# A change to a kernel

A Trainium2 kernel in raw Bass. Each change is traced through the code before it is run; then its result is given, and at the end why.

## The inputs

From the reference program:

~~~python
D_MODEL = 1024
BATCH = 1
SEQ = 1024
DEPTH = 1
DEC_BATCH = 8
DEC_SEQ = 1
PAST_LEN = 4096
PAGE_SIZE = 128
ATTN_WIDTH = D_MODEL // 2
POOL_WIDTH = D_MODEL - ATTN_WIDTH
N_HEADS = 8
HEAD_DIM = ATTN_WIDTH // N_HEADS
POOL_WINDOWS = (2, 4, 8, 16)
N_POOL_GROUPS = len(POOL_WINDOWS)
POOL_GROUP_DIM = POOL_WIDTH // N_POOL_GROUPS
POOL_STATE_LEN = max(POOL_WINDOWS) - 1
D_FF = -(-8 * D_MODEL // 768) * 256
IN_COLS = 3 * ATTN_WIDTH + N_HEADS + POOL_WIDTH
QBLOCK = 128
DEEPNORM_ALPHA = (2.0 * DEPTH) ** 0.25
DEEPNORM_BETA = (8.0 * DEPTH) ** -0.25
LN_EPS = 1e-5
NEG_INF = -1e30
kernel_name = "hymba_fox_poolformer_deepnorm_step"
~~~

The reference program's inputs, by name, type and shape:

~~~text
x_prompt: float32 [1, 1024, 1024]
x_sample: float32 [8, 1, 1024]
cache_k: float32 [1, 320, 128, 8, 64]
cache_v: float32 [1, 320, 128, 8, 64]
cache_logf: float32 [1, 320, 128, 8]
state_pool: float32 [1, 8, 15, 512]
page_table: int32 [8, 32]
w_in: float32 [1, 1024, 2056]
b_f: float32 [1, 8]
w_pool: float32 [1, 4, 128, 128]
pool_scale: float32 [1, 512]
w_o: float32 [1, 1024, 1024]
ln1_g: float32 [1, 1024]
ln1_b: float32 [1, 1024]
w_gate: float32 [1, 1024, 2816]
w_up: float32 [1, 1024, 2816]
w_down: float32 [1, 2816, 1024]
ln2_g: float32 [1, 1024]
ln2_b: float32 [1, 1024]
~~~

## The kernel

This version passes the check below. Parts that the changes do not touch are left out, as marked.

~~~python
from contextlib import ExitStack
import numpy as np
import concourse.bass as bass
from concourse import mybir
F32 = mybir.dt.float32
F32R = mybir.dt.float32r
I32 = mybir.dt.int32
U32 = mybir.dt.uint32
ALU = mybir.AluOpType
ACT = mybir.ActivationFunctionType
AX = mybir.AxisListType
P = 128
D = 1024
KC = D // P
ROWS = 1024
RT = ROWS // P
# ... lines 17 to 20 left out
PAIRS = H // 2
STEPS = 2 * RT
GROUPS = 4
STATE = 15
NPAGE = 32
CH = 4
NCH = NPAGE // CH
# ... lines 28 to 34 stand in the diff
DFF = 2816
FT = DFF // P
SCALE = HD ** -0.5
# ... lines 38 to 41 left out
NWT = 3 * PAIRS + GROUPS
WS = 3
# ... lines 44 to 51 left out
SLOTS = PAIRS * STEPS
def product_steps():
    share = [RT + 4 - s % RT for s in range(STEPS) for _ in range(2)]
    chunks, last = {}, {}
    for p in range(PAIRS):
        positions = range(3 * p + 3, 3 * p + 6) if p + 1 < PAIRS else range(3 * PAIRS, NWT)
        steps = [(n, m, k) for n in positions for m in range(3) for k in range(KC)]
        at = 0
        for c in range(2 * STEPS):
# ... lines 61 to 64 left out
            at = to
    return chunks, last
CHUNKS, LASTSLOT = product_steps()
ENTRY = {n + WS: x for n, x in LASTSLOT.items() if n + WS < NWT}
# ... lines 69 to 103 left out
ESLOTS = [x for x in range(8, 48) if x % STEPS not in (0, 1, 11, 12, 13)]
EMUL = tuple(ESLOTS[n * len(ESLOTS) // EARLY] for n in range(EARLY))
# ... lines 106 to 150 left out
def numbered(names):
    return {name: n for n, name in enumerate(names)}
def build(nc, t):
    ctx = ExitStack()
    with ctx:
        def sb(name, shape, dt=F32):
            return ctx.enter_context(nc.sbuf_tensor(name, shape, dt))
        def sem(name):
# ... lines 159 to 168 stand in the diff
        AR = sb("AR", [P, 10 * D + 16])
        ident = sb("ident_sb", [P, P])
# ... lines 171 to 207 left out
        PSM = ctx.enter_context(nc.psum_tensor("PSM", [P, 8, HALF], F32))
# ... lines 209 to 212 left out
        S = PSM[:, 0:2, :].rearrange("p a n -> p (a n)")
# ... lines 214 to 219 left out
        def output_weights(m):
# ... lines 221 to 223 left out
            else:
                part = (WH, WL) if m in (0, 3) else (R2, R2)
                at = 2 * (m in (1, 4))
# ... lines 227 to 240 left out
        TB = PSM[:, 4:6, :].rearrange("p a n -> p (a n)")
# ... lines 242 to 244 left out
        sc = SC[:].rearrange("p t h -> p (t h)")
        xs_raw, wf_raw = sc[:, 2 * KC * NB:3 * KC * NB], sc[:, 3 * KC * NB:]
# ... lines 247 to 260 stand in the diff
        LF, LS = ACC[:, 0:2, :], ACC[:, 2:4, :]
        GT = ACC[:, 0:2, :]
# ... lines 263 to 269 stand in the diff
        UN = WR[0:STATE, 2, AW:D]
        PROD = WR[32:32 + NB, 2, AW:D]
        XR = AR[:, 4 * D:8 * D].rearrange("p (i n) -> p i n", i=HRT)
        WP = QB[:].rearrange("p (g n) -> p g n", g=GROUPS)
        STT = WR[0:NB * STATE, 2, 0:AW]
# ... lines 275 to 306 left out
        def slots():
            return [(x, *divmod(x, STEPS)) for x in range(SLOTS + 2)]
        order, torder = ["F"], ["F", ("kn", 0)]
# ... lines 310 to 322 stand in the diff
        def raw_slot(e):
            return e % WS if e < KC + 2 * WS else 0
        def raw_count(e):
            return 16 * sum(raw_slot(n) == raw_slot(e) for n in range(e + 1))
        def x_entered(k):
            return 1 if k == 0 else k + 2
        xswf_ld, small_ld, raw_ld = sem("xswf_ld"), sem("small_ld"), [sem(f"raw_ld{n}") for n in range(WS)]
        consts, cons_hi = sem("consts"), sem("cons_hi")
        small_hi, small_lo = sem("small_hi"), sem("small_lo")
        ent_hi, ent_lo = sem("ent_hi"), sem("ent_lo")
        s_full, s_free, pt_full, pt_free, o_full, o_free = (
            sem(n) for n in ("s_full", "s_free", "pt_full", "pt_free", "o_full", "o_free"))
        tb_full, tb_free = sem("tb_full"), sem("tb_free")
        ob_full, ob_free = sem("ob_full"), sem("ob_free")
# ... lines 337 to 341 left out
        suf_scan, conv_hi, conv_lo = sem("suf_scan"), sem("conv_hi"), sem("conv_lo")
        kn_st, vn_st, e_done, inv_done = sem("kn_st"), sem("vn_st"), sem("e_done"), sem("inv_done")
        pt_hi, vn_kept, home_done = sem("pt_hi"), sem("vn_kept"), sem("home_done")
# ... lines 345 to 352 left out
        ffn_ld = [sem(f"ffn_ld{n}") for n in range(WS)]
# ... lines 354 to 358 left out
        ke_ld = [sem(f"ke_ld{n}") for n in range(KE)]
        qw_ld = [sem("qw_ld0"), sem("qw_ld1")]
        qw_used, q_st, sc_st, sc_ld = (sem(n) for n in ("qw_used", "q_st", "sc_st", "sc_ld"))
        v_ld = [sem("v_ld0"), sem("v_ld1")]
        k_mul, k_red, v_used, bank6_zero = sem("k_mul"), sem("k_red"), sem("v_used"), sem("bank6_zero")
        m_max, m_t, m_dg, m_b, m_sub, m_exp, m_sum, den_full, den_inv = (
            sem("m_" + n) for n in ("max", "t", "dg", "b", "sub", "exp", "sum", "den", "inv"))
# ... lines 366 to 369 left out
        e_ld, e_cs, e_gs, e_g1, e_sum, e_var, e_sd, e_rs, e_x1, e_t, e_xt, e_vec_ld = (
            sem("e_" + n) for n in ("ld", "cs", "gs", "g1", "sum", "var", "sd", "rs", "x1", "t", "xt", "vec_ld"))
# ... lines 372 to 374 left out
        def _(sp):
# ... lines 376 to 384 left out
            def entry(e):
                if e >= WS:
                    before = max(n for n in range(e) if raw_slot(n) == raw_slot(e))
                    sp.wait_ge(ent_lo, before + 1)
# ... lines 389 to 392 left out
                sp.dma_start(WR[:, raw_slot(e), :], src).then_inc(raw_ld[raw_slot(e)], 16)
            def row_bias(p, hh):
                sp.dma_start(NF[hh], negF_d[2 * p + hh:2 * p + hh + 1, :].to_broadcast([P, ROWS])).then_inc(nf_ld[hh], 16)
# ... lines 396 to 404 left out
            def query_weights(p):
                if p == 0:
                    sp.wait_ge(ent_lo, KC + WS + 1)
                elif p == 1:
                    sp.wait_ge(ent_lo, KC + 2 * WS)
                elif p == 2:
# ... lines 411 to 417 stand in the diff
                else:
                    pages(n, KE_SLOTS, n, t["cache_k"], ke_ld)
            def early_scores(b):
                sp.wait_ge(k_red, NKP * (b + 1))
                sp.dma_start(SC_d[b].rearrange("p (t h) -> p t h", h=H), EARLY_SCORES[b % 2]).then_inc(sc_st, 16)
            def queries(b):
                if b >= 1:
                    sp.wait_ge(k_mul, NKP * b)
                sp.dma_start(QB[:], q_d[b:b + 1, :].to_broadcast([P, AW])).then_inc(qb_ld, 16)
            for e in range(WS, KC + 2 * WS):
                entry(e)
            sp.wait_ge(negF_st, 16)
            for hh in range(2):
                row_bias(0, hh)
            query_weights(0)
            entry(KC + 2 * WS)
# ... lines 434 to 437 left out
            query_weights(2)
            query_weights(3)
# ... lines 440 to 451 stand in the diff
                    if ENTRY[n - 1] + 2 == x:
                        entry(KC + n)
# ... lines 454 to 459 left out
                for n in range(KE, EARLY):
# ... lines 461 to 466 left out
                if x == ERED[-1] + 1:
                    early_scores(NE - 1)
                    sp.wait_ge(k_mul, EARLY)
                    sp.dma_start(WP, t["w_pool"]).then_inc(mix_ld, 16)
            def output_load_raw(m):
                if m >= 1:
                    sp.wait_ge(wo_lo, m)
                sp.dma_start(WR[:, 0:2, :].rearrange("p a n -> p (a n)"), t["w_o4"][OCHUNK[m]]).then_inc(wo_ld, 16)
            def keys(n):
                if n >= KS:
                    pages(EARLY + n, KR, n % KS, t["cache_k"], k_ld, k_red, EARLY + n - KS + 1)
                else:
                    pages(EARLY + n, KR, n, t["cache_k"], k_ld)
            def weight_tile(e):
                kind, f, _ = WORDER[e]
                if e >= WS:
                    sp.wait_ge(ffn_lo, e - WS + 1)
# ... lines 484 to 489 stand in the diff
            sp.wait_ge(s_free, U["s", SLOTS - 1] + 1)
            for i in range(HRT):
                if i == 2:
                    sp.wait_ge(ob_full, O["pv", SLOTS - 1] + 1)
                sp.dma_start(XR[:, i, :], t["x"][i * P:(i + 1) * P, :]).then_inc(xr_ld, 16)
            sp.wait_ge(ob_full, O["pv", SLOTS - 1] + 1)
            output_load_raw(2)
            sp.wait_ge(sn_st, 16 * 3)
            sp.wait_ge(ob_free, O["sw"] + 1)
            sp.wait_ge(tb_free, T["un"] + 1)
# ... lines 500 to 510 left out
            for i in range(HRT, RT):
                sp.dma_start(ACC[:, i, :], t["x"][i * P:(i + 1) * P, :]).then_inc(x_ld, 16)
# ... lines 513 to 527 left out
            def stream_tile(n):
                if n < 2:
                    sp.wait_ge(k_red, NB * NKP)
# ... lines 531 to 592 left out
            for i in range(RT - 2):
                sp.wait_ge(n2_b, i + 1)
                sp.dma_start(t["y_p"][i * P:(i + 1) * P, :], ACC[:, i, :]).then_inc(y_st, 16)
# ... lines 596 to 606 left out
            sp.wait_ge(kn_st, 16 * PAIRS)
            sp.wait_ge(vn_st, 16 * PAIRS)
        @block.gpsimd
        def _(pool):
# ... lines 611 to 626 left out
            pool.wait_ge(ob_free, O["ft"] + 1)
            pool.dma_start(t["f_p"].rearrange("(i p) h -> p i h", p=P), f_rows).then_inc(misc_st, 16)
            pool.dma_start(t["f_s"], f_new[:]).then_inc(misc_st, 16)
            def multiply(n):
                b, c = divmod(n, NKP)
                if n < EARLY:
                    pool.wait_ge(ke_ld[n % KE], 16 * KP * (n // KE + 1))
                    keys = KE_SLOTS[n % KE]
                else:
                    m = n - EARLY
                    pool.wait_ge(k_ld[m % KS], 16 * KP * (m // KS + 1))
                    keys = KR[m % KS]
                if c == 0:
                    pool.wait_ge(qb_ld, 16 * (b + 1))
# ... lines 641 to 646 stand in the diff
                pool.wait_ge(ent_lo, e)
                hi, lo = WH[:, tile_slot(n), :], WL[:, tile_slot(n), :]
                pool.tensor_tensor(lo, WR[:, raw_slot(e), :], hi.bitcast(F32), ALU.subtract).then_inc(ent_lo, 1)
            for x, p, s in slots():
                if x == 6:
# ... lines 652 to 668 stand in the diff
            pool.wait_ge(pads, 2)
            for g in reversed(range(GROUPS)):
                n = NWT - 1 - g
# ... lines 672 to 674 left out
                u = ACC[:, GROUPS + g, :]
                pool.tensor_copy(UT[:, g, 0:STATE], u[:, ROWS - STATE:]).then_inc(u_tail, 1)
                at = WIN_AT[0]
# ... lines 678 to 685 left out
            pool.wait_ge(tb_free, T["un"] + 1)
            pool.dma_start(t["p_p"], UN).then_inc(misc_st, 16)
            pool.wait_ge(tb_free, T["sn", 1] + 1)
# ... lines 689 to 692 left out
            def rest(e):
# ... lines 694 to 696 left out
                pool.tensor_tensor(lo, WR[:, raw_weight(e), :], hi.bitcast(F32), ALU.subtract).then_inc(ffn_lo, 1)
# ... lines 698 to 710 left out
            for i in range(RT - 1):
# ... lines 712 to 715 left out
                pool.tensor_tensor(ACC[:, i, cols], ACC[:, i, cols], LB2[:, cols], ALU.add).then_inc(n2_b, 1)
        @block.scalar
        def _(act):
            def entry_hi(e):
                act.wait_ge(raw_ld[raw_slot(e)], raw_count(e))
                if e == 1 or e > KC:
                    n = 0 if e == 1 else e - KC
                    if n >= WS:
                        act.wait_ge(pt_full, 3 * (n - WS) + 3)
# ... lines 725 to 727 left out
                act.copy(dst, WR[:, raw_slot(e), :]).then_inc(ent_hi, 1)
            def keep(n, m):
# ... lines 730 to 732 left out
                elif 3 <= n < 3 * PAIRS:
                    kind, p = n % 3, n // 3
                    if kind == 0:
# ... lines 736 to 753 stand in the diff
                    act.copy(SST[:, TILES[n], :], third(n, m)[:, LASTW:])
                    act.copy(raw_product(n, m), third(n, m)[:, 0:LASTW]).then_inc(pt_free, 1)
            def query_hi(p, hh):
                a = slice(64 * hh, 64 * hh + 64)
                act.wait_ge(pt_free, 9 * p + 3)
                if p >= 1:
                    act.wait_ge(s_full, U["s", STEPS * (p - 1) + RT * hh + RT - 1] + 1)
                act.copy(R2[a, 3 * hh, :], QX[a, :]).then_inc(conv_hi, 1)
            def key_hi(p, hh, n):
                a, b = slice(64 * hh, 64 * hh + 64), slice(64 - 64 * hh, 128 - 64 * hh)
                act.wait_ge(pt_free, 9 * p + 6)
                if p >= 1:
                    act.wait_ge(s_full, U["s", STEPS * (p - 1) + RT * hh + RT - 1] + 1)
                act.copy(R2[(a, b)[n], 3 * hh + 1, :], KX[p % 2][a, :]).then_inc(conv_hi, 1)
            def store_rows(kind, p):
                if kind == "kn":
                    act.wait_ge(tb_free, T["kn", p] + 1)
                else:
                    act.wait_ge(vn_kept, p + 1)
                src, dst, stored = (KN, t["k_p"], kn_st) if kind == "kn" else (VN, t["v_p"], vn_st)
                act.dma_start(dst[:, p * P:(p + 1) * P].rearrange("(i q) n -> q i n", q=P),
                              src.rearrange("q (i n) -> q i n", i=RT)).then_inc(stored, 16)
# ... lines 776 to 789 stand in the diff
                act.wait_ge(ob_free, O["pv", STEPS * p + STEPS - 1] + 1)
                act.wait_ge(g_st, 16 * NB)
                act.copy(ACC[:, p, :], HOME[p]).then_inc(home_done, 1)
            def output_hi(m):
                act.wait_ge(wo_ld, 16 * (m + 1))
                if m == 0:
                    act.wait_ge(pt_full, 3 * (NWT - 1))
# ... lines 797 to 802 stand in the diff
                act.copy(hi, WR[:, 0:2, :]).then_inc(wo_hi, 1)
            def cat_rows_hi(half, k):
                act.wait_ge(pt_full, 3 * NWT)
                if k == 0:
                    act.wait_ge(home_done, 1)
                elif k < PAIRS:
                    act.wait_ge(ob_free, O["pv", STEPS * k + STEPS - 1] + 1)
# ... lines 810 to 812 left out
                act.copy(XH[:, k, hc], ACC[:, k, hc]).then_inc(cat_hi, 1)
            act.wait_ge(xswf_ld, 32)
            act.copy(XH[:, :, ROWS:], xs_raw.rearrange("p (k n) -> p k n", k=KC)).then_inc(small_hi, 1)
            act.copy(wfH[:].rearrange("p k n -> p (k n)"), wf_raw).then_inc(small_hi, 1)
# ... lines 817 to 821 left out
            act.copy(identR[:], ident[:]).then_inc(cons_hi, 1)
            act.copy(causalR[:], causal).then_inc(cons_hi, 1)
# ... lines 824 to 841 left out
            entry_hi(KC + WS + 1)
            entry_hi(KC + WS + 2)
            for x, p, s in slots():
                if x < SLOTS:
                    w = (x % RT + 1) * P
                    act.wait_ge(s_free, U["s", x] + 1)
# ... lines 848 to 854 stand in the diff
                if s == 3 and p < PAIRS:
                    store_rows("vn", p)
                if s == 11 and p + 1 < PAIRS:
                    key_rows(p + 1)
                if x < SLOTS:
                    for n, m, k in CHUNKS[p, 2 * s]:
                        if k == KC - 1:
                            keep(n, m)
                v = x - 1
# ... lines 864 to 872 stand in the diff
                            keep(n, m)
                if s == 10 and p + 1 < PAIRS:
# ... lines 875 to 893 left out
            def tile_hi(e):
                kind, f, _ = WORDER[e]
                act.wait_ge(ffn_ld[raw_weight(e)], 16 * (e // WS + 1))
# ... lines 897 to 906 left out
                act.copy(weight_slot(kind, f)[0], WR[:, raw_weight(e), :]).then_inc(ffn_hi, 1)
# ... lines 908 to 910 left out
            def rows_hi(v):
                act.wait_ge(tb_full, T["x1", v] + 1)
                act.copy(XH[:, :, v * P:(v + 1) * P], TB.rearrange("p (k n) -> p k n", k=KC)).then_inc(x1_hi, 1)
            def rows_alpha(v):
                act.wait_ge(x1_hi, v + 1)
                act.mul(ACC[:, v, :], ACC[:, v, :], ALPHA).then_inc(n1_alpha, 1)
# ... lines 917 to 1017 left out
        def _(pe):
# ... lines 1019 to 1052 left out
            for k in range(KC):
# ... lines 1054 to 1059 left out
                for at, (a, b) in enumerate(((0, 0), (1, 0), (0, 1))):
                    if k == 0 and at == 2:
                        pe.wait_ge(small_lo, 2)
                        pe.wait_ge(ent_lo, 1)
                    for m in range(3):
                        ins = pe.matmul(fbank[m], w[a][:, k, :], x[b][:, k, m * TH:(m + 1) * TH],
                                        start=(k == 0 and at == 0), stop=(k == KC - 1 and at == 2))
                        if k == KC - 1 and at == 2 and m >= 1:
                            ins.then_inc((s_full, tb_full)[m - 1], 1)
# ... lines 1069 to 1077 left out
            pe.transpose(ob[0:NB, RT * H:(RT + 1) * H], fz[:, ROWS:FRW], ident[0:H, 0:H]).then_inc(ob_full, 1)
            claim_tb(T["kn", 0])
            pe.wait_ge(pt_free, 6)
            turn(lambda i: KX[0][:, i * P:(i + 1) * P]).then_inc(tb_full, 1)
            pe.wait_ge(cons_hi, 2)
            def scores(x, p, s):
                hh, i = s // RT, s % RT
                if i == 0:
                    pe.wait_ge(conv_hi, 6 * p + 3 * hh + 3)
                    pe.wait_ge(conv_lo, 6 * p + 3 * hh + 3)
# ... lines 1088 to 1098 left out
            def weighted_values(v):
                p, at = divmod(v, STEPS)
                hh, i = at // RT, at % RT
                claim_ob(O["pv", v])
                pe.wait_ge(inv_done, v + 1)
                pe.transpose(OB[0:HD, 2 * P:3 * P], rinv[:, i, hh:hh + 1].to_broadcast([P, HD]), ident[:])
                pe.wait_ge(tb_free, T["t", v] + 1)
# ... lines 1106 to 1112 stand in the diff
                ps, at = claim(U["w", g]), window(g)
                pe.wait_ge(mix_ld, 16 * 3)
                for half in range(2):
                    hc = slice(half * HALF, (half + 1) * HALF)
                    ins = pe.matmul(ps[:, hc], WP[:, g, :], AR[:, at + half * HALF:at + (half + 1) * HALF],
                                    start=True, stop=True)
                ins.then_inc(s_full, 1)
            def sample_queries(m):
                ob = claim_ob(O["q", m])
                for p in (2 * m, 2 * m + 1):
# ... lines 1123 to 1135 stand in the diff
                    pe.wait_ge(suf_scan, 2)
                    ob = claim_ob(O["c"])
                    for m in range(2):
                        ins = pe.matmul(ob[:, m * H:(m + 1) * H], cum, suftot[:, m, :], start=True, stop=True)
                    ins.then_inc(ob_full, 1)
                if x in (4, 5):
# ... lines 1142 to 1148 stand in the diff
                if s == 11 and p + 1 < PAIRS:
                    claim_tb(T["kn", p + 1])
                    pe.wait_ge(pt_free, 9 * p + 15)
                    turn(lambda i: KX[(p + 1) % 2][:, i * P:(i + 1) * P]).then_inc(tb_full, 1)
                if x < SLOTS:
# ... lines 1154 to 1156 left out
                if 0 <= v < SLOTS:
                    claim_tb(T["t", v])
                    pe.wait_ge(e_done, v + 1)
                    turn(lambda i: L[v % 2][:, i * P:(i + 1) * P], n=v % RT + 1).then_inc(tb_full, 1)
                if x in MIXSLOT:
                    mixer(MIXSLOT[x])
# ... lines 1163 to 1168 stand in the diff
                for j in range(8):
                    ins = pe.transpose(TB[0:NB, j * P:(j + 1) * P], SST[:, 8 * m + j, :], ident[:])
                ins.then_inc(tb_full, 1)
            turn_sample(0)
            turn_sample(1)
            ob = claim_ob(O["sp"])
# ... lines 1175 to 1177 left out
            ins.then_inc(ob_full, 1)
# ... lines 1179 to 1182 left out
            ins.then_inc(tb_full, 1)
            mixer(0)
            def sample_mixer():
# ... lines 1186 to 1189 left out
                ins.then_inc(ob_full, 1)
            def rows_turn(v):
                claim_tb(T["x1", v])
                pe.wait_ge(n1_b, v + 1)
                turn(lambda k: ACC[:, v, k * P:(k + 1) * P]).then_inc(tb_full, 1)
# ... lines 1195 to 1404 left out
        def _(dve):
            link = Chain(dve, dve_chain)
            def entry_lo(e):
                dve.wait_ge(ent_hi, e + 1)
                if e == 1 or e > KC:
                    n = 0 if e == 1 else e - KC
                    hi, lo = WH[:, tile_slot(n), :], WL[:, tile_slot(n), :]
# ... lines 1412 to 1426 stand in the diff
                dve.wait_ge(k_mul, n + 1)
                if n < EARLY:
                    if c == 0 and b >= 2:
                        dve.wait_ge(sc_st, 16 * (b - 1))
                    keys, out = KE_SLOTS[n % KE], EARLY_SCORES[b % 2]
                else:
                    if n == EARLY:
# ... lines 1434 to 1437 left out
                dve.tensor_reduce(out[:, c * KP:(c + 1) * KP, :].rearrange("p j h -> p (j h)"),
                                  keys.rearrange("p (a n) -> p a n", n=HD), AX.X, ALU.add).then_inc(k_red, 1)
            def mixer_input(g):
                at = window(g)
# ... lines 1442 to 1446 left out
                dve.scalar_tensor_tensor(out=win[:, 16:], in0=win[:, 16:], scalar=0.5 ** (g + 1), in1=u[:, 16:],
                                         op0=ALU.mult, op1=ALU.subtract).then_inc(d_done, 1)
            def mixer_output(g):
                dve.wait_ge(s_full, U["w", g] + 1)
                dve.wait_ge(u_tail, GROUPS - g)
                dve.tensor_scalar(ACC[:, GROUPS + g, :], S, psc[:, g:g + 1], None, ALU.mult).then_inc(s_free, 1)
# ... lines 1453 to 1465 left out
            def keep_sample(m):
                dve.wait_ge(tb_full, T["sn", m] + 1)
                dve.tensor_copy(SN[:, m * D:(m + 1) * D], TB[0:NB, :]).then_inc(tb_free, 1)
            dve.wait_ge(small_hi, 2)
            dve.tensor_tensor(wfL[:].rearrange("p k n -> p (k n)"), wf_raw,
                              wfH[:].rearrange("p k n -> p (k n)").bitcast(F32), ALU.subtract).then_inc(small_lo, 1)
            dve.tensor_tensor(XL[:, :, ROWS:], xs_raw.rearrange("p (k n) -> p k n", k=KC), XH[:, :, ROWS:].bitcast(F32),
                              ALU.subtract).then_inc(small_lo, 1)
            entry_lo(0)
            dve.wait_ge(raw_ld[1], 16)
            dve.tensor_copy(WH[:, tile_slot(0), :], WR[:, 1, :]).then_inc(ent_hi, 1)
# ... lines 1477 to 1481 left out
            dve.wait_ge(tb_full, T["F"] + 1)
            for m, bank in enumerate((0, 1, 4)):
                ins = dve.tensor_scalar(fz[:, m * TH:(m + 1) * TH], PSM[0:H, bank, 0:TH], bfc[:], None, ALU.add)
                ins.then_inc(tb_free if m == 2 else s_free if m == 1 else dve_chain, 1)
            link.n += 1
            dve.wait_ge(dve_chain, link.n)
            dve.wait_ge(s_free, 1)
            dve.wait_ge(tb_free, 1)
# ... lines 1490 to 1496 stand in the diff
            link(dve.tensor_tensor(fa, fa, fnf, ALU.add))
            link(dve.tensor_single_scalar(fz, fz, 0.0, ALU.min))
            dve.tensor_tensor(fz, fz, fa, ALU.subtract).then_inc(f_done, 1)
# ... lines 1500 to 1514 stand in the diff
                q, r = divmod(v, STEPS)
                hh, i = r // RT, r % RT
                rows, dims = slice(i * P, (i + 1) * P), slice(64 * hh, 64 * hh + HD)
                dve.wait_ge(ob_full, O["pv", v] + 1)
                if v == 0:
                    dve.wait_ge(conv_lo, 6)
# ... lines 1521 to 1528 stand in the diff
                dve.tensor_tensor(out, out, OB[0:HD, 2 * P:3 * P], ALU.mult).then_inc(ob_free, 1)
            for x, p, s in slots():
                if x < SLOTS:
                    hh, i = s // RT, s % RT
                    w = (i + 1) * P
                    dve.wait_ge(s_full, U["s", x] + 1)
                    if i == 0:
                        dve.wait_ge(nf_ld[hh], 16 * (p + 1))
                    if x >= 2:
# ... lines 1538 to 1554 stand in the diff
                if x in (3, 5):
                    m = (x - 3) // 2
                    dve.wait_ge(ob_full, O["q", m] + 1)
                    dve.tensor_copy(QB[0:NB, 2 * m * P:(2 * m + 2) * P], OB[0:NB, 0:2 * P]).then_inc(ob_free, 1)
                if x == 2:
                    dve.wait_ge(suf_scan, 2)
                    dve.wait_ge(ob_full, O["c"] + 1)
                    for m in range(2):
                        ls = LS[:, m, :].rearrange("p (h k) -> p h k", h=H)
                        tot = OB[:, m * H:(m + 1) * H].rearrange("p (h o) -> p h o", o=1).to_broadcast([P, H, P])
                        ins = dve.tensor_tensor(ls, tot, ls, ALU.subtract)
                    ins.then_inc(ob_free, 1)
                if x in (4, 5):
                    m = x - 4
# ... lines 1569 to 1575 stand in the diff
                                      parts[:, :, 0, :].bitcast(F32), ALU.subtract).then_inc(tb_free, 1)
                v = x - 1
                if 0 <= v < SLOTS:
# ... lines 1579 to 1586 stand in the diff
                    if ERED[n] == x and EMUL.index(EMUL[n]) != n:
                        reduce_keys(n)
                if x in MIXSLOT:
# ... lines 1590 to 1594 left out
                    dve.tensor_copy(suftot[:, x, :], LS[:, x, :].rearrange("p (h k) -> p h k", h=H)[:, :, P - 1]
                                    ).then_inc(suf_scan, 1)
                if x + 1 in MIXSLOT:
# ... lines 1598 to 1603 stand in the diff
                cols = slice(c * OCW, (c + 1) * OCW)
                dve.scalar_tensor_tensor(out=ACC[:, i, cols], in0=(XR if i < HRT else ACC)[:, i, cols], scalar=ALPHA,
# ... lines 1606 to 1631 left out
            def rows_lo(v):
                cols = slice(v * P, (v + 1) * P)
                dve.wait_ge(x1_hi, v + 1)
                dve.tensor_tensor(XL[:, :, cols], TB.rearrange("p (k n) -> p k n", k=KC),
                                  XH[:, :, cols].bitcast(F32), ALU.subtract).then_inc(tb_free, 1)
            def row_maximum(b):
# ... lines 1638 to 1640 left out
                else:
                    dve.wait_ge(k_red, b * NKP + NKP)
# ... lines 1643 to 1969 left out
        "w_in": tiles(pair_order, P), "wf": chunked(wf).reshape(P, -1), "bf": arr["b_f"].reshape(H, 1),
# ... lines 1971 to 1998 left out
~~~

## The check

Each version is built for the chip and then run in the instruction-level simulator with its race detector on. The run must end, and the outputs must be finite and agree with the reference within bounds. A version can fail by a data race, a semaphore race, a deadlock, NaN or inf, wrong values, a read of memory that it has not written, or a refusal by the build. The simulator fills memory that was never written with NaN and refuses most reads of bytes that still belong to an earlier tile.

## Change 1, to the kernel above

~~~diff
--- before.py
+++ after.py
@@ -28,7 +28,7 @@
 KP = 2
 NKP = NPAGE // KP
 KS = 3
-KE = 3
+KE = 2
 NE = 2
 EARLY = NE * NKP
 POOL_PAGES = 320
@@ -159,10 +159,14 @@
             return ctx.enter_context(nc.semaphore(name))
         XH = sb("XH", [P, KC, XW], F32R)
         XL = sb("XL", [P, KC, XW], F32R)
+        with nc.sbuf_tensor("SPLITW", [P, WS * D], F32R) as SPLITW:
+            pass
         WR = sb("WR", [P, WS, D])
         WH = sb("WH", [P, WS, D], F32R)
         WL = sb("WL", [P, WS, D], F32R)
         R2 = sb("R2", [P, 6, D], F32R)
+        with nc.sbuf_tensor("SPLITA", [P, RT * D], F32R) as SPLITA:
+            pass
         ACC = sb("ACC", [P, RT, D])
         with nc.sbuf_tensor("SPLIT", [P, 8 * D], F32R) as SPLIT:
             pass
@@ -247,14 +251,23 @@
         f_rows = sc[:, 3 * KC * NB:].rearrange("p (i h) -> p i h", h=H)
         PD, PND = PDN[:, 0], PDN[:, 1]
         L = [AR[:, n * D:(n + 1) * D] for n in (0, 1)]
-        PT = SPLIT[:, 2 * D:4 * D].rearrange("p (k a n) -> p k a n", k=RT, a=2)
+        def split_rows(v):
+            if v % 2 == 0:
+                home = SPLIT[:, 2 * D:4 * D]
+            elif v < SLOTS - STEPS:
+                home = SPLITA[:, 4 * D:6 * D]
+            elif v < SLOTS - RT:
+                home = SPLITW[:, D:3 * D]
+            else:
+                home = R2[:, 0:2, :].rearrange("p a n -> p (a n)")
+            return home.rearrange("p (k a n) -> p k a n", k=RT, a=2)
         NF = [AR[:, n * D:(n + 1) * D] for n in (4, 5)]
         VHL = SPLIT[:, 6 * D:8 * D].rearrange("p (k h a n) -> p k h a n", k=RT, h=2, a=2)
         VST = AR[:, 8 * D:9 * D]
         KN = AR[:, 9 * D:10 * D]
-        VN = ACC[:, 5, :]
+        VN = KN
         QX = ACC[:, 6, :]
-        KX = [ACC[:, 7, :], ACC[:, 4, :]]
+        KX = [ACC[:, 7, :], ACC[:, 3, :]]
         FRW = ROWS + NB
         fz, fa, fb, fnf = (AR[0:H, n * 1040:n * 1040 + FRW] for n in range(4))
         fone = AR[0:H, 4160:4160 + ROWS]
@@ -263,7 +276,7 @@
         scanmask = ACC[:, 4, :]
         cum = PR[:].rearrange("p t h -> p (t h)")[:, 0:P]
         SST = sc[:, 0:NWT * NB].rearrange("p (j b) -> p j b", b=NB)
-        KE_SLOTS = [ACC[:, 3, :], WR[:, 2, :], WR[:, 1, :]]
+        KE_SLOTS = [WR[:, 2, :], WR[:, 1, :]]
         EARLY_SCORES = [PR[:], PDN[:].rearrange("p a q n -> p (a q n)").rearrange("p (t h) -> p t h", h=H)]
         WIN_AT = (8 * D + 8, 9 * D + 16)
         SN = AR[0:NB, 2 * D:2 * D + NWT * P]
@@ -310,13 +323,13 @@
         for x, p, s in slots():
             order += [("s", x)] if x < SLOTS else []
             torder += [("g", x - 4)] if x in (4, 5) else []
-            torder += [("vn", p)] if s == 1 and p < PAIRS else []
+            torder += [("vn", p)] if s == 2 and p < PAIRS else []
             torder += [("kn", p + 1)] if s == 11 and p + 1 < PAIRS else []
             torder += [("t", x - 1)] if 1 <= x <= SLOTS else []
             order += [("w", MIXSLOT[x])] if x in MIXSLOT else []
         U = numbered(order + [("w", 0)])
         T = numbered(torder + [("sn", 0), ("sn", 1), "un"] + [("x1", i) for i in range(RT)])
-        O = numbered(["ft", ("pv", 0), "c", ("pv", 1), ("q", 0), ("pv", 2), ("pv", 3), ("q", 1)] + [("pv", x) for x in range(4, SLOTS)]
+        O = numbered(["ft", "c", ("pv", 0), ("q", 0), ("pv", 1), ("pv", 2), ("q", 1)] + [("pv", x) for x in range(3, SLOTS)]
                     + ["sp", "sw"])
         def entered(n):
             return 2 if n == 0 else KC + n + 1
@@ -411,7 +424,7 @@
                     sp.wait_ge(qw_used, 1)
                 else:
                     sp.wait_ge(ob_full, O["q", 0] + 1)
-                sp.dma_start(KE_SLOTS[1 + p % 2], t["w_in"][3 * p]).then_inc(qw_ld[p % 2], 16)
+                sp.dma_start(KE_SLOTS[p % 2], t["w_in"][3 * p]).then_inc(qw_ld[p % 2], 16)
             def early_keys(n):
                 if n >= KE:
                     pages(n, KE_SLOTS, n % KE, t["cache_k"], ke_ld, k_red, n - KE + 1)
@@ -440,12 +453,11 @@
             for x, p, s in slots():
                 if x == 6:
                     sp.wait_ge(tb_full, T["g", 1] + 1)
-                    early_keys(0)
                     sp.wait_ge(ob_free, O["q", 1] + 1)
                     sp.dma_start(q_d, QB[0:NB, :]).then_inc(q_st, 16)
                     sp.wait_ge(qw_used, 2)
+                    early_keys(0)
                     early_keys(1)
-                    early_keys(2)
                     sp.wait_ge(q_st, 16)
                     queries(0)
                 for n in range(2 * WS + 1, NWT):
@@ -484,6 +496,7 @@
                 sp.dma_start(WR[:, raw_weight(e), :], weight_source(kind, f)).then_inc(ffn_ld[raw_weight(e)], 16)
             sp.wait_ge(ent_lo, KC + NWT)
             sp.wait_ge(k_red, EARLY)
+            sp.wait_ge(ob_full, O["pv", SLOTS - RT - 1] + 1)
             output_load_raw(0)
             sp.dma_start(STT, t["state"]).then_inc(stt_ld, 16)
             output_load_raw(1)
@@ -641,6 +654,18 @@
                 keys = keys.rearrange("p (j n) -> p j n", j=KP)
                 pool.tensor_tensor(keys, keys, QB[:].rearrange("p (o n) -> p o n", o=1).to_broadcast([P, KP, AW]),
                                    ALU.mult).then_inc(k_mul, 1)
+            def query_lo(p, hh):
+                a, b = slice(64 * hh, 64 * hh + 64), slice(64 - 64 * hh, 128 - 64 * hh)
+                pool.wait_ge(conv_hi, 6 * p + 3 * hh + 1)
+                pool.tensor_tensor(R2[b, 3 * hh, :], QX[a, :], R2[a, 3 * hh, :].bitcast(F32), ALU.subtract
+                                  ).then_inc(conv_lo, 1)
+                pool.wait_ge(conv_lo, 6 * p + 3 * hh + 1)
+            def key_lo(p, hh, n):
+                a, b = slice(64 * hh, 64 * hh + 64), slice(64 - 64 * hh, 128 - 64 * hh)
+                pool.wait_ge(conv_hi, 6 * p + 3 * hh + 2)
+                pool.tensor_tensor(R2[(a, b)[n], 3 * hh + 2, :], KX[p % 2][a, :], R2[a, 3 * hh + 1, :].bitcast(F32),
+                                  ALU.subtract).then_inc(conv_lo, 1)
+                pool.wait_ge(conv_lo, 6 * p + 3 * hh + 2 + n)
             def entry_rest(n):
                 e = KC + n
                 pool.wait_ge(ent_hi, e + 1)
@@ -652,17 +677,25 @@
                     pool.wait_ge(tb_free, T["g", 1] + 1)
                     for b in range(NB):
                         pool.dma_start(G_d[b], GT[:, b // 4, (b % 4) * NPAGE * H:(b % 4 + 1) * NPAGE * H]).then_inc(g_st, 16)
-                if s == 2 and 1 <= p < PAIRS - 1:
-                    pool.wait_ge(conv_lo, 6 * p + 6)
-                if s == 14 and p + 1 < PAIRS - 1:
-                    pool.wait_ge(conv_lo, 6 * (p + 1) + 3)
+                if s in (0, 1) and 1 <= p < PAIRS or s in (11, 12, 13) and p + 1 < PAIRS:
+                    pool.wait_ge(k_mul, sum(at < x for at in EMUL))
+                    pool.wait_ge(ent_lo, KC + 2 * WS + sum(ENTRY[n] + 1 < x for n in range(2 * WS, NWT)))
+                if s == 11 and p + 1 < PAIRS:
+                    query_lo(p + 1, 0)
+                if s in (12, 13) and p + 1 < PAIRS:
+                    key_lo(p + 1, 0, s - 12)
+                if s == 0 and 1 <= p < PAIRS:
+                    query_lo(p, 1)
+                if s == 1 and 1 <= p < PAIRS:
+                    key_lo(p, 1, 0)
+                    key_lo(p, 1, 1)
                 for n in range(2 * WS, NWT):
                     if ENTRY[n] + 1 == x:
                         entry_rest(n)
                 for n in range(EARLY):
                     if EMUL[n] == x:
                         multiply(n)
-            pool.wait_ge(kn_st, 16 * PAIRS)
+            pool.wait_ge(vn_st, 16 * PAIRS)
             pool.wait_ge(tb_free, T["vn", PAIRS - 1] + 1)
             for at in WIN_AT:
                 pool.memset(AR[:, at - 8:at], 0.0).then_inc(pads, 1)
@@ -736,18 +769,18 @@
                         act.wait_ge(conv_lo, 6 * (p - 1) + 4)
                     elif kind == 2:
                         act.wait_ge(tb_full, T["vn", p - 1] + 1)
-                    elif p >= 2:
+                    elif p == 1:
+                        act.wait_ge(tb_full, T["g", 1] + 1)
+                    else:
                         act.wait_ge(conv_lo, 6 * (p - 2) + 6)
                         act.wait_ge(tb_full, T["kn", p - 2] + 1)
                         if p == 2:
                             act.wait_ge(home_done, 1)
                 elif n >= 3 * PAIRS:
                     g = TILES[n] - 3 * PAIRS
-                    if g == 0:
-                        act.wait_ge(tb_full, T["kn", PAIRS - 1] + 1)
-                    act.wait_ge(conv_lo, 6 * (PAIRS - 1) + (6 if g == 0 else 4) if g in (0, 2) else 6 * (PAIRS - 1))
-                    if g == 1:
-                        act.wait_ge(vn_st, 16 * PAIRS)
+                    act.wait_ge(conv_lo, 6 * (PAIRS - 1) + 4 * (g == 2))
+                    if g <= 1:
+                        act.wait_ge(ob_full, O["pv", SLOTS - STEPS - 1] + 1)
                 if m < 2:
                     act.copy(raw_product(n, m), third(n, m)).then_inc(pt_free, 1)
                 else:
@@ -776,14 +809,14 @@
             def key_rows(p):
                 act.wait_ge(tb_full, T["kn", p] + 1)
                 if p >= 1:
-                    act.wait_ge(kn_st, 16 * p)
+                    act.wait_ge(vn_st, 16 * p)
                 act.copy(KN, TB).then_inc(tb_free, 1)
                 store_rows("kn", p)
             def value_rows(p):
                 act.wait_ge(tb_full, T["vn", p] + 1)
                 if p >= 1:
                     act.wait_ge(ob_full, O["pv", STEPS * p - 1] + 1)
-                    act.wait_ge(vn_st, 16 * p)
+                act.wait_ge(kn_st, 16 * (p + 1))
                 act.copy(VHL.rearrange("p k h a n -> p (k h) a n")[:, :, 0, :], TB.rearrange("p (k n) -> p k n", n=HD))
                 act.copy(VN, TB).then_inc(vn_kept, 1)
             def keep_home(p):
@@ -797,6 +830,8 @@
                 elif m < 3:
                     act.wait_ge(pt_full, 3 * NWT)
                     act.wait_ge(s_full, U["s", SLOTS - 1] + 1)
+                    if m == 1:
+                        act.wait_ge(ob_full, O["pv", SLOTS - 1] + 1)
                 else:
                     act.wait_ge(o_full, OINDEX[(HRT - 1, 0) if m == 3 else (RT - 1, 1)] + 1)
                 hi = (WH[:, 0:2, :], R2[:, 0:2, :], R2[:, 4:6, :], WH[:, 0:2, :], R2[:, 0:2, :])[m]
@@ -848,7 +883,7 @@
                     act.activation(L[x % 2][:, 0:w], L[x % 2][:, 0:w], ACT.Exp, scale=-1.0,
                                    bias=negm[:, x % 2:x % 2 + 1], accum_out=rsum[:, x % 2:x % 2 + 1]
                                    ).then_inc(e_done, 1)
-                if s == 1 and p < PAIRS:
+                if s == 2 and p < PAIRS:
                     value_rows(p)
                 if s == 2 and p == 1:
                     keep_home(p - 1)
@@ -864,9 +899,11 @@
                 if 0 <= v < SLOTS:
                     n = v % RT + 1
                     act.wait_ge(tb_full, T["t", v] + 1)
-                    if v >= 1:
-                        act.wait_ge(ob_full, O["pv", v - 1] + 1)
-                    act.copy(PT[:, 0:n, 0, :], TB[:, 0:n * P].rearrange("p (k n) -> p k n", n=P)).then_inc(pt_hi, 1)
+                    if v >= 2:
+                        act.wait_ge(ob_full, O["pv", v - 2] + 1)
+                    if v == SLOTS - STEPS + 1:
+                        act.wait_ge(k_red, EARLY)
+                    act.copy(split_rows(v)[:, 0:n, 0, :], TB[:, 0:n * P].rearrange("p (k n) -> p k n", n=P)).then_inc(pt_hi, 1)
                 if x < SLOTS:
                     for n, m, k in CHUNKS[p, 2 * s + 1]:
                         if k == KC - 1:
@@ -1106,7 +1143,7 @@
                 pe.wait_ge(tb_free, T["vn", p] + 1)
                 for kt in range(i + 1):
                     ins = pe.matmul(OB[:, 0:2 * P], VHL[:, kt, hh].rearrange("p a n -> p (a n)"),
-                                    PT[:, kt].rearrange("p a n -> p (a n)"), start=(kt == 0), stop=(kt == i))
+                                    split_rows(v)[:, kt].rearrange("p a n -> p (a n)"), start=(kt == 0), stop=(kt == i))
                 ins.then_inc(ob_full, 1)
             def mixer(g):
                 pe.wait_ge(d_done, GROUPS - g)
@@ -1123,13 +1160,11 @@
                     pe.wait_ge(qw_ld[p % 2], 16 * (p // 2 + 1))
                     for k in range(KC):
                         ins = pe.matmul(ob[0:NB, (p % 2) * P:(p % 2 + 1) * P], xs_raw[:, k * NB:(k + 1) * NB],
-                                        KE_SLOTS[1 + p % 2][:, k * P:(k + 1) * P], start=(k == 0), stop=(k == KC - 1))
+                                        KE_SLOTS[p % 2][:, k * P:(k + 1) * P], start=(k == 0), stop=(k == KC - 1))
                     ins.then_inc(ob_full if p % 2 else qw_used, 1)
             for x, p, s in slots():
                 if x < SLOTS:
                     scores(x, p, s)
-                if x >= 2:
-                    weighted_values(x - 2)
                 if x in (3, 5):
                     sample_queries((x - 3) // 2)
                 if x == 2:
@@ -1142,7 +1177,7 @@
                     pe.wait_ge(ob_free, O["c"] + 1)
                     claim_tb(T["g", x - 4])
                     turn(lambda h: LS[:, x - 4, h * P:(h + 1) * P]).then_inc(tb_full, 1)
-                if s == 1 and p < PAIRS:
+                if s == 2 and p < PAIRS:
                     claim_tb(T["vn", p])
                     pe.wait_ge(pt_free, 9 * p + 9)
                     turn(lambda i: VST[:, i * P:(i + 1) * P]).then_inc(tb_full, 1)
@@ -1163,6 +1198,8 @@
                 if x < SLOTS:
                     for n, m, k in CHUNKS[p, 2 * s + 1]:
                         product_step(n, m, k)
+                if x >= 2:
+                    weighted_values(x - 2)
             def turn_sample(m):
                 pe.wait_ge(pt_free, 3 * NWT)
                 claim_tb(T["sn", m])
@@ -1412,15 +1449,15 @@
                 else:
                     hi, lo = (part[:, max(0, e - 1), 0:ROWS] for part in (XH, XL))
                 dve.tensor_tensor(lo, WR[:, raw_slot(e), :], hi.bitcast(F32), ALU.subtract).then_inc(ent_lo, 1)
-            def query_lo(p, hh):
+            def first_query_lo(hh):
                 a, b = slice(64 * hh, 64 * hh + 64), slice(64 - 64 * hh, 128 - 64 * hh)
-                dve.wait_ge(conv_hi, 6 * p + 3 * hh + 1)
+                dve.wait_ge(conv_hi, 3 * hh + 1)
                 dve.tensor_tensor(R2[b, 3 * hh, :], QX[a, :], R2[a, 3 * hh, :].bitcast(F32), ALU.subtract
                                   ).then_inc(conv_lo, 1)
-            def key_lo(p, hh, n):
+            def first_key_lo(hh, n):
                 a, b = slice(64 * hh, 64 * hh + 64), slice(64 - 64 * hh, 128 - 64 * hh)
-                dve.wait_ge(conv_hi, 6 * p + 3 * hh + 2)
-                dve.tensor_tensor(R2[(a, b)[n], 3 * hh + 2, :], KX[p % 2][a, :], R2[a, 3 * hh + 1, :].bitcast(F32),
+                dve.wait_ge(conv_hi, 3 * hh + 2)
+                dve.tensor_tensor(R2[(a, b)[n], 3 * hh + 2, :], KX[0][a, :], R2[a, 3 * hh + 1, :].bitcast(F32),
                                   ALU.subtract).then_inc(conv_lo, 1)
             def reduce_keys(n):
                 b, c = divmod(n, NKP)
@@ -1490,7 +1527,7 @@
             dve.scalar_tensor_tensor(out=fa, in0=fz, scalar=-1.0, in1=fz, op0=ALU.mult, op1=ALU.max).then_inc(f_z, 1)
             dve.wait_ge(f_t, 1)
             dve.tensor_scalar(fnf, fb, 1.0, None, ALU.add).then_inc(f_u, 1)
-            query_lo(0, 0)
+            first_query_lo(0)
             dve.wait_ge(f_l, 1)
             link(dve.tensor_scalar(fnf, fnf, -1.0, None, ALU.add))
             link(dve.tensor_tensor(fnf, fb, fnf, ALU.subtract))
@@ -1500,15 +1537,15 @@
             dve.wait_ge(f_done, 1)
             link(dve.tensor_tensor_scan(fnf[:, 0:ROWS], fone, fz[:, 0:ROWS], 0.0, ALU.mult, ALU.subtract))
             dve.tensor_scalar(fnf[:, 0:ROWS], fnf[:, 0:ROWS], 1.0 / SCALE, None, ALU.mult).then_inc(f_done, 1)
-            key_lo(0, 0, 0)
-            key_lo(0, 0, 1)
+            first_key_lo(0, 0)
+            first_key_lo(0, 1)
             dve.wait_ge(ob_full, O["ft"] + 1)
             dve.wait_ge(small_lo, 2)
             link(dve.tensor_copy(f_rows.rearrange("p i h -> p (i h)"), OB[:, 0:RT * H]))
             dve.tensor_copy(f_new[:], OB[0:NB, RT * H:(RT + 1) * H]).then_inc(ob_free, 1)
-            query_lo(0, 1)
-            key_lo(0, 1, 0)
-            key_lo(0, 1, 1)
+            first_query_lo(1)
+            first_key_lo(1, 0)
+            first_key_lo(1, 1)
             for n in range(WS):
                 entry_lo(KC + WS + n)
             def output_rows(v):
@@ -1521,8 +1558,9 @@
                     dve.wait_ge(tb_free, T["kn", 0] + 1)
                 elif r == 0 and q == 1:
                     dve.wait_ge(g_st, 16 * NB)
-                elif r == 0 and q == 3:
-                    dve.wait_ge(k_red, EARLY)
+                elif r == 0 and q == PAIRS - 1:
+                    dve.wait_ge(conv_lo, 6 * PAIRS)
+                    dve.wait_ge(tb_full, T["kn", PAIRS - 1] + 1)
                 out = HOME[q][dims, rows]
                 link(dve.tensor_reduce(out, OB[0:HD, 0:2 * P].rearrange("p (a n) -> p n a", a=2), AX.X, ALU.add))
                 link(dve.tensor_tensor(out, out, OB[HD:P, 0:P], ALU.add))
@@ -1538,17 +1576,8 @@
                         dve.wait_ge(tb_full, T["t", x - 2] + 1)
                     dve.tensor_tensor_reduce(L[x % 2][:, 0:w], S[:, 0:w], NF[hh][:, 0:w], -SCALE, 3e38,
                                              ALU.add, ALU.min, negm[:, x % 2:x % 2 + 1]).then_inc(s_free, 1)
-                if s == 11 and p + 1 < PAIRS:
-                    query_lo(p + 1, 0)
-                if s in (12, 13) and p + 1 < PAIRS:
-                    key_lo(p + 1, 0, s - 12)
-                if s == 0 and 1 <= p < PAIRS:
-                    query_lo(p, 1)
-                if s == 1 and 1 <= p < PAIRS:
-                    key_lo(p, 1, 0)
-                    key_lo(p, 1, 1)
-                if x >= 2:
-                    output_rows(x - 2)
+                if x >= 3:
+                    output_rows(x - 3)
                 for n in range(EARLY):
                     if ERED[n] == x and EMUL.index(EMUL[n]) == n:
                         reduce_keys(n)
@@ -1569,7 +1598,7 @@
                     dve.wait_ge(tb_full, T["g", m] + 1)
                     dve.tensor_copy(GT[:, m, :].rearrange("p (r h) -> p r h", h=H),
                                     TB.rearrange("p (h r) -> p r h", h=H)).then_inc(tb_free, 1)
-                if s == 1 and p < PAIRS:
+                if s == 2 and p < PAIRS:
                     dve.wait_ge(vn_kept, p + 1)
                     parts = VHL.rearrange("p k h a n -> p (k h) a n")
                     dve.tensor_tensor(parts[:, :, 1, :], TB.rearrange("p (k n) -> p k n", n=HD),
@@ -1579,8 +1608,9 @@
                     q, r = divmod(v, STEPS)
                     hh, i = r // RT, r % RT
                     dve.wait_ge(pt_hi, v + 1)
-                    dve.tensor_tensor(PT[:, 0:i + 1, 1, :], TB[:, 0:(i + 1) * P].rearrange("p (k n) -> p k n", n=P),
-                                      PT[:, 0:i + 1, 0, :].bitcast(F32), ALU.subtract).then_inc(tb_free, 1)
+                    part = split_rows(v)
+                    dve.tensor_tensor(part[:, 0:i + 1, 1, :], TB[:, 0:(i + 1) * P].rearrange("p (k n) -> p k n", n=P),
+                                      part[:, 0:i + 1, 0, :].bitcast(F32), ALU.subtract).then_inc(tb_free, 1)
                     dve.wait_ge(e_done, v + 1)
                     dve.reciprocal(rinv[:, i, hh:hh + 1], rsum[:, v % 2:v % 2 + 1]).then_inc(inv_done, 1)
                 for n in range(EARLY):
@@ -1598,6 +1628,7 @@
                     mixer_input(MIXSLOT[x + 1])
                 if x == SLOTS - 2:
                     output_lo(0)
+            output_rows(SLOTS - 1)
             def output(n):
                 i, c = OUTPUT[n]
                 dve.wait_ge(o_full, n + 1)
~~~

### Trace

1. The hunks, in order.
- `KE` goes from 3 to 2.
- `SPLITW` and `SPLITA` are F32R names opened and closed just before `WR` and `ACC`.
- `PT` becomes `split_rows(v)`. `VN` moves to `KN`, and `KX[1]` moves from ACC[4] to ACC[3].
- `KE_SLOTS` loses ACC[3].
- The orders T (`vn` at s==2) and O (`c` first, `q` shifted) change.
- `query_weights` indexing, the order of SP loads at x==6, and an SP wait on `pv` 55 before `output_load_raw(0)` change.
- Pool gains `query_lo`/`key_lo` with self-waits, and its tail waits on `vn_st`.
- ACT changes its `keep` waits, the `KN`/`VN` handshake, `output_hi(1)`, `value_rows` at s==2, and the split copy's waits.
- PE moves `weighted_values` to the end of the slot.
- DVE keeps only the first pair's lows, delays `output_rows` to x-3, and adds one after the loop.

2. Aliases. Each new name is released at once and the next allocation takes the space, as `SPLIT` does with AR. SPLITW has 3*1024 words over WR, and SPLITA has 8*1024 over ACC. SLOTS=64 and STEPS=16. Even v uses AR 2D:4D. Odd v 1..47 uses ACC[4:6], 49..55 uses WR[1:3], and 57..63 uses R2[0:2]. There is no net growth.

3. First odd write, v=1, at ACT x=2. Can ACC[4] still be `scanmask`? PE at x=2 waits `suf_scan` 2 before `c`, and issues the transpose T["t",1] later. ACT waits for that transpose. The scans precede the `suftot` copies, so the mask is dead. ACC[5] was already overwritten by the old VN at x=1.

4. Middle trips. v and v+2 share a home, and the copy waits `ob_full` for pv v-2, which PE finishes at the end of x-1. At v=49 ACT also waits `k_red` EARLY=32, because WR[1] and WR[2] were key slots. Could that wait hang at x=50? The old DVE waited on the same count in `output_rows(48)` at x=50, ahead of its reductions there, so ERED ends by 49. EMUL ends at 47 by hand (27 slots, index 26). ERED's lines are left out, and this argument takes its list to be independent of KE.

5. Last trips. v=57 writes R2[0:2]. The readers there are the hh=0 scores, ending at x=55, before T["t",57] on PE. SP overwrites WR[0:2] and STT in WR[2] only after pv 55, the last SPLITW reader. `output_hi(1)` writes R2[0:2] after pv 63. The call position of `output_hi(1)` is left out; its raw load needs `wo_lo` 1, which DVE produces from `output_lo(0)` at x=62. Nothing printed closes a cycle.

6. O order. PE emits c (x=2), pv0 (x=2 end), q0 and pv1 (x=3), pv2 (x=4), q1 and pv3 (x=5). The list is ft, c, pv0, q0, pv1, pv2, q1, pv3, which is equal. DVE frees c at 2, pv0 then q0 at 3, pv1 at 4, pv2 then q1 at 5, pv3 at 6. For q0 PE needs pv0 freed, which DVE does at x=3 before it waits for q0. The loop's last x is 65, so pv62 is evacuated there and the added `output_rows(SLOTS - 1)` handles pv63.

7. T order. The list gives g, vn, kn, t inside a slot, and PE emits them the same way. `vn` at s==2 precedes pv(16p) at the end of that slot, and that matmul waits `tb_free` of vn. ACT's `value_rows(1)` at x=18 waits pv15, finished at x=17, so VHL is free. `keep_home(0)` at x=18 waits `ob_free` pv15. DVE's `output_rows(15)` at x=18 precedes DVE's `vn_kept` wait, so there is no cycle.

8. KN/VN. `key_rows(p)` waits `vn_st` 16p. `value_rows(p)` waits `kn_st` 16(p+1): 16 for p=0, 64 for p=3. Each DMA is awaited at its full count before the next copy. Pool's tail memset at 9D+8 overlaps VN and waits `vn_st` 64, which also implies the last key store.

9. KX[1]=ACC[3]. Is its first write, `keep(4,0)`, after LS[:,1] has been read? It waits `tb_full` g1. Product steps place it near x=6, against g1 at x=5, so it does not stall forever. Next, DVE writes HOME[3] in `output_rows(48)` after `conv_lo` 24 and `kn` 3. Twenty-four guarantees only `conv_hi` 23, so ACT's last `key_hi(3,1,1)` needs another cover. pv48 requires ACT's `pt_hi` 49 at x=49. The call sites of `key_hi` are partly left out, but pool's x=48 and 49 steps correspond to an ACT issue around x=47 to 48. HOME's own definition is left out.

10. QX and the mixers. `keep` for queries waits 6(p-1)+4, the new Pool `query_lo(p-1,1)`. Of the last groups, g=2 waits 22, g=3 waits 18, and g<=1 waits pv47, the last SPLITA reader.

11. `conv_lo` has two incrementing engines. DVE gives 1..6 and Pool 7..24. Pool's first increment follows `conv_hi` 7. ACT reaches it near x=10, after `s_free` for slot 10, and those scores follow PE's `conv_lo` 6 wait at x=8. Hence no mixed count. Pool's own waits resolve to 6p+3hh+1, +2, +3, one per instruction.

12. Pool cores. The Trainium skill's GPSIMD Engine Reference warns that successive Pool instructions are not a barrier between cores. Query output shifts by 64 partitions. The waits on `k_mul` counts, on `ent_lo` = KC+2*WS+earlier entries, and on `conv_lo` after each low cover this. Entry 6 has e=KC+6, so the base count agrees. Whether an output shifted by 64 partitions is legal on Pool is not stated by the Trainium skill. All operands are SBUF and two-input subtraction is already used there, with an F32R output.

13. Two key slots. Slot 0 (WR[2]) is last used by query weight p=2, covered by `qw_used` 2. Slot 1 (WR[1]) is last used by p=3, covered by `ob_free` q1. Later load n waits `k_red` n-1, the reduction of n-2. A double multiply at X has n+1 needing n-1 reduced, and DVE does that without needing Pool's slot-X multiply. This holds as far as the left-out ERED permits.

14. Weighing. No certain fault was found. The riskiest new access is the split rows of v=49 to 55 in WR, closed by `act.wait_ge(k_red, EARLY)` on entry and SP's wait on pv 55 on exit. The residual risk is Pool's partition-shifted subtraction and the unprinted call positions. The forecast is a clean run.

Verdict before the run: it passes the check (chance of passing: 77 in 100).

### Result

The version passed the check. It also gave the right result on a Trainium2 chip.

## Why change 1 passed

A near version failed with a data race:

~~~text
RaceCondition: Serialization hazard (Pool instruction with Q7 core 4 writing SBUF partitions 64-79 then Pool instruction with Q7 core 0 writing SBUF partitions 64-79): the earlier instruction is Pool instruction #31 and engine Pool is only synchronized with Pool instructions through #28 when the current instruction issues; two Q7 cores both reading, or both writing, the same 16 SBUF partitions at the same time can corrupt data and hang the Pool engine (seen on trn2 hardware). Make the Pool engine wait for the earlier instruction's completion before it issues the current one.
Earlier instruction:
[cut]
~~~

From that version to this one (the hunks that bear on the fault; 5 others are left out):

~~~diff
--- before.py
+++ after.py
@@ -660,4 +660,5 @@
                 pool.tensor_tensor(R2[b, 3 * hh, :], QX[a, :], R2[a, 3 * hh, :].bitcast(F32), ALU.subtract
                                   ).then_inc(conv_lo, 1)
+                pool.wait_ge(conv_lo, 6 * p + 3 * hh + 1)
             def key_lo(p, hh, n):
                 a, b = slice(64 * hh, 64 * hh + 64), slice(64 - 64 * hh, 128 - 64 * hh)
@@ -665,4 +666,5 @@
                 pool.tensor_tensor(R2[(a, b)[n], 3 * hh + 2, :], KX[p % 2][a, :], R2[a, 3 * hh + 1, :].bitcast(F32),
                                   ALU.subtract).then_inc(conv_lo, 1)
+                pool.wait_ge(conv_lo, 6 * p + 3 * hh + 2 + n)
             def entry_rest(n):
                 e = KC + n
@@ -676,4 +678,7 @@
                     for b in range(NB):
                         pool.dma_start(G_d[b], GT[:, b // 4, (b % 4) * NPAGE * H:(b % 4 + 1) * NPAGE * H]).then_inc(g_st, 16)
+                if s in (0, 1) and 1 <= p < PAIRS or s in (11, 12, 13) and p + 1 < PAIRS:
+                    pool.wait_ge(k_mul, sum(at < x for at in EMUL))
+                    pool.wait_ge(ent_lo, KC + 2 * WS + sum(ENTRY[n] + 1 < x for n in range(2 * WS, NWT)))
                 if s == 11 and p + 1 < PAIRS:
                     query_lo(p + 1, 0)
~~~

The easiest place to break was the move of the low-part subtractions to Pool. `query_lo` writes `R2[b, 3 * hh, :]` from `QX[a, :]`, so input and output start 64 partitions apart. The Q7 cores are counted from each operand's start partition, so different cores can touch the same 16 partitions in neighbouring Pool instructions.

The rule comes from the message: two Q7 cores both reading or both writing the same 16 partitions need Pool to wait for the earlier instruction. The near version issued these subtractions with no Pool wait on earlier Pool work. Its run reports core 4 writing partitions 64-79, then core 0 writing them, with Pool synchronized only through #28 while #31 was open. A low part covers only 64 partitions, four cores, so the earlier write by core 4 comes from a wider instruction that starts at partition 0, likely an `entry_rest` or a `multiply`. The later one starts at 64, as a low part's output does; the text that would name them is cut.

Two things close it here. Before the low parts, Pool waits `k_mul` for `sum(at < x for at in EMUL)` and `ent_lo` for all earlier entries. After each one it waits `conv_lo` at 6p+3hh+1 or 6p+3hh+2+n, so what follows starts after it. Five other hunks of the near diff are not shown.

The trace in hindsight. The forecast was right. Step 12 decided it: it named the missing barrier between Q7 cores and the `k_mul`, `ent_lo` and `conv_lo` waits that supply it. It rested on the skill page's stale-read warning; the message states the wider rule for two reads or two writes.

False in one detail: step 10 gives the wait at 6(p-1)+4 to the new Pool `query_lo(p-1,1)` for every pair. For p=1 the count is 4, and that increment comes from DVE's `first_query_lo(1)`. The count is the right one either way, so the conclusion holds.

The result settles the 64-partition shift on Pool, in step 12, and the absence of a stall. Steps 4, 5, 9 and 13 rested on left-out lines: `ERED`, the call positions of `output_hi` and `key_hi`, and `HOME`.

To carry over. When partition-shifted elementwise work moves onto Pool, check each Pool instruction before and after it for a completion wait wherever different Q7 cores would touch the same 16 partitions, two writes or two reads included.
